# A change to a kernel

A Trainium2 kernel in raw Bass for eight cores. Each change is traced through the code before it is run; then its result is given, and at the end why.

## The inputs

From the reference program:

~~~python
D_MODEL = 2048
BATCH = 8
SEQ = 2048
DEPTH = 1
HEAD_DIM = 64
MIX_WIDTH = D_MODEL
DIFF_WIDTH = MIX_WIDTH // 2
DIFF_HEADS = DIFF_WIDTH // (2 * HEAD_DIM)
SWA_WIDTH = MIX_WIDTH - DIFF_WIDTH
SWA_Q_HEADS = SWA_WIDTH // HEAD_DIM
SWA_KV_HEADS = SWA_Q_HEADS // 4
SWA_GROUP = SWA_Q_HEADS // SWA_KV_HEADS
WINDOW = 128
Q_BLOCK = 128
D_FF = -(-8 * D_MODEL // (3 * 256)) * 256
RMS_EPS = 1e-5
DIFF_Q_COLS = DIFF_HEADS * 2 * HEAD_DIM
DIFF_K_COLS = DIFF_HEADS * 2 * HEAD_DIM
DIFF_V_COLS = DIFF_HEADS * 2 * HEAD_DIM
SWA_Q_COLS = SWA_Q_HEADS * HEAD_DIM
SWA_K_COLS = SWA_KV_HEADS * HEAD_DIM
SWA_V_COLS = SWA_KV_HEADS * HEAD_DIM
IN_COLS = DIFF_Q_COLS + DIFF_K_COLS + DIFF_V_COLS + SWA_Q_COLS + SWA_K_COLS + SWA_V_COLS
def setup_inputs(seed: int = 0) -> dict:
    key = jax.random.key(seed)
    ks = jax.random.split(key, 16)
    f32 = jnp.float32
    nrm = lambda k, shape, s: jax.random.normal(k, shape, f32) * s
    return {
        "x": nrm(ks[0], (BATCH, SEQ, D_MODEL), 1.0),
        "attn_norm_w": 1.0 + nrm(ks[1], (DEPTH, D_MODEL), 0.02),
        "w_in": nrm(ks[2], (DEPTH, D_MODEL, IN_COLS), D_MODEL ** -0.5),
        "lambda_q1": nrm(ks[3], (DEPTH, HEAD_DIM), 0.1),
        "lambda_k1": nrm(ks[4], (DEPTH, HEAD_DIM), 0.1),
        "lambda_q2": nrm(ks[5], (DEPTH, HEAD_DIM), 0.1),
        "lambda_k2": nrm(ks[6], (DEPTH, HEAD_DIM), 0.1),
        "subln_w": 1.0 + nrm(ks[7], (DEPTH, 2 * HEAD_DIM), 0.02),
        "sinks": nrm(ks[8], (DEPTH, SWA_Q_HEADS), 0.5),
        "w_out": nrm(ks[9], (DEPTH, MIX_WIDTH, D_MODEL), MIX_WIDTH ** -0.5),
        "ffn_norm_w": 1.0 + nrm(ks[10], (DEPTH, D_MODEL), 0.02),
        "w_gate": nrm(ks[11], (DEPTH, D_MODEL, D_FF), D_MODEL ** -0.5),
        "w_up": nrm(ks[12], (DEPTH, D_MODEL, D_FF), D_MODEL ** -0.5),
        "w_down": nrm(ks[13], (DEPTH, D_FF, D_MODEL), D_FF ** -0.5),
        "final_norm_w": 1.0 + nrm(ks[14], (D_MODEL,), 0.02),
    }
~~~

## The kernel

This version passes the check below. Parts that the changes do not touch are left out, as marked.

~~~python
import math
from dataclasses import dataclass, field
import numpy as np
import concourse.bass as bass
import concourse.mybir as mybir
from concourse.bass_utils import run_bass_kernel_spmd
F32 = mybir.dt.float32
BF16 = mybir.dt.bfloat16
AF = mybir.ActivationFunctionType
ALU = mybir.AluOpType
AX = mybir.AxisListType
S = 2048
D = 2048
NK = 16
GT = 512
EPS = 1e-5
LAMBDA_INIT = 0.8 - 0.6 * math.exp(-0.3 * 0)
SLOPE_D = [2.0 ** (-8.0 * (h + 1) / 8) for h in range(8)]
SLOPE_S = [2.0 ** (-8.0 * (h + 1) / 16) for h in range(16)]
NSLOT = 5
NOBF = 3
XAHEAD = 4
LAG = 2
THIRDS = [(0, 15), (15, 30), (30, 44)]
SPANS = [(t, 0, GT) for _ in range(2) for t in range(4)] + [(0, 0, GT), (1, 0, GT), (2, 0, GT),
                                                           (3, 0, 256), (3, 256, 384), (3, 384, GT)]
NSPAN = len(SPANS)
UNITS = ([("d", h) for h in range(7, 1, -1)] + [("w", c, i) for c in range(2) for i in range(4)]
         + [("d", 1), ("d", 0)])
KBUF = [0, 1, 0, 1, 0, 1] + [0] * 4 + [1] * 4 + [0, 1]
VBUF = [0, 0, 1, 1, 0, 0] + [1] * 8 + [0, 0]
VSET = {4: 2, 6: 4, 14: 3}
def heads_of(u):
    return [u[1], u[1]] if u[0] == "d" else [8 * u[1] + u[2], 8 * u[1] + 4 + u[2]]
def chunk_of(u):
    return u[1] if u[0] == "d" else 8 + 4 * u[1] + u[2]
def qk_columns():
    cols = [np.arange(128) + h * 128 for h in range(8)]
    cols += [np.arange(128) + 1024 + h * 128 for h in range(8)]
    for c in range(2):
        for i in range(4):
            a, b = 8 * c + i, 8 * c + 4 + i
            cols.append(np.concatenate([np.arange(64) + 3072 + a * 64, np.arange(64) + 3072 + b * 64]))
    cols += [np.arange(128) + 4096 + c * 128 for c in range(2)]
    return cols
def v_columns():
    cols = [np.concatenate([np.arange(128) + 2048 + h * 128 for h in (a, a - 1)]) for a in (7, 5, 3, 1)]
    return cols + [np.arange(256) + 4352]
def out_rows():
    rows = [np.arange(1024)]
    for c in range(2):
        for i in range(4):
            for hd in (8 * c + i, 8 * c + 4 + i):
                rows.append(1024 + hd * 64 + np.arange(64))
    return np.concatenate(rows)
@dataclass
class Dense:
    kind: str
    a: int
    tg: int
    pieces: list
    unit: int = 0
    count: int = 16
    cost: float = 1.0
    first: bool = False
    k0: int = 0
    bank: int = 0
    cols: tuple = (0, GT)
    sid: int = -1
    seq: int = 0
@dataclass
class Item:
    job: int
    mms: list
    exps: list
    blocks: list
    masks: list
    first: bool = False
    last: bool = False
BIAS_G = [(h, dd) for h in range(7, 1, -1) for dd in range(-3, 13)]
BIAS_D = [(0, h, d) for h in (1, 0) for d in range(5)] + [(1, h, d) for h in range(16) for d in range(2)]
BIAS_AT = {("g",) + b: n for n, b in enumerate(BIAS_G)}
BIAS_AT.update({b: len(BIAS_G) + n for n, b in enumerate(BIAS_D)})
NBIAS = len(BIAS_AT)
def far(h, d):
    return d > 0 and SLOPE_D[h] * (128 * (d - 1) + 1) > 124.0
def items_of(u, g, job):
    T0 = 4 * g
    out = []
    if u[0] == "d" and u[1] >= 2:
        h = u[1]
        for kt in range(T0):
            nq = sum(not far(h, T0 + j - kt) for j in range(4))
            if nq:
                b = BIAS_AT["g", h, T0 - kt]
                out.append(Item(job, [(kt, 0, nq, 0)], [(0, nq * 128, (b, b))],
                                [(kt, q, q * 128) for q in range(nq)], []))
        b = [BIAS_AT["g", h, -j] for j in range(4)]
        out.append(Item(job, [(T0, 0, 4, 0)], [(0, 512, (b[0], b[0]))],
                        [(T0, q, q * 128) for q in range(4)], [(0, 1, "C")]))
        out.append(Item(job, [(T0 + 1, 1, 3, 0), (T0 + 3, 3, 1, 384)],
                        [(0, 384, (b[1], b[1])), (384, 128, (b[3], b[3]))],
                        [(T0 + 1, q, (q - 1) * 128) for q in (1, 2, 3)] + [(T0 + 3, 3, 384)],
                        [(0, 1, "C"), (384, 1, "C")]))
        out.append(Item(job, [(T0 + 2, 2, 2, 0)], [(0, 256, (b[2], b[2]))],
                        [(T0 + 2, q, (q - 2) * 128) for q in (2, 3)], [(0, 1, "C")]))
    else:
        hd = heads_of(u)
        ds = range(2) if u[0] == "w" else [d for d in range(16) if not far(u[1], d)]
        for d in ds:
            qs = [q for q in range(4) if T0 + q - d >= 0]
            if not qs:
                continue
            b = tuple(BIAS_AT[int(u[0] == "w"), x, d] for x in hd)
            mask = [(qs[0] * 128, len(qs), "C")] if d == 0 else [(qs[0] * 128, len(qs), "P")] if u[0] == "w" else []
            out.append(Item(job, [(T0 + q - d, q, 1, q * 128) for q in qs], [(qs[0] * 128, len(qs) * 128, b)],
                            [(T0 + q - d, q, q * 128) for q in qs], mask))
    out[0].first = True
    out[-1].last = True
    return out
class Plan:
    def __init__(self):
        self.steps = []
        self.groups = []
        self.items = []
        self.jobs = []
        self.pieces = []
        self.piece_last = []
        self.slot = []
        self.slot_turn = []
        self.empty = {"q": 0, "k": 0, "v": 0, "x2": 0, "g": 0, "u": 0}
        self.banks = list(range(8))
        self.turn = 0
        self.rest = []
        self.done = 0
        self.build()
    def step(self, *s):
        self.steps.append(s)
    def bank(self):
        b = self.banks[self.turn % len(self.banks)]
        self.turn += 1
        return b
    def piece(self, *p):
        self.pieces.append(p)
        self.piece_last.append(-1)
        r = len(self.pieces) - 1
        slot = r if r <= NSLOT else (r - 1) % NSLOT
        self.slot.append(slot)
        self.slot_turn.append(self.slot[:r].count(slot) + 1)
        return r
    def follower(self, r):
        return None if r == NSLOT else r + NSLOT + (1 if r < NSLOT else 0)
    def begin(self, grp):
        n = len(self.groups)
        self.groups.append(grp)
        grp.bank = self.bank()
        grp.first = any(self.piece_last[r] < 0 for r in grp.pieces)
        kind = {"o": "x2", "d": "x2"}.get(grp.kind, grp.kind)
        self.empty[kind] += 1
        grp.seq = self.empty[kind]
        for r in grp.pieces:
            self.piece_last[r] = n
        return n
    def projections(self, units):
        out = []
        for n in units:
            u = UNITS[n]
            first_of_c = u[0] == "w" and u[2] == 0
            qrow = u[1] if u[0] == "d" else 16 + 4 * u[1] + u[2]
            r = self.piece("wi", qrow)
            out += [Dense("q", qrow, tg, [r], n) for tg in range(4)]
            if u[0] == "d" or first_of_c:
                krow = 8 + u[1] if u[0] == "d" else 24 + u[1]
                r = self.piece("wi", krow)
                out += [Dense("k", krow, tg, [r], n) for tg in range(4)]
            if n in VSET:
                rs = [self.piece("wv", VSET[n], half) for half in range(2)]
                out += [Dense("v", VSET[n], tt, rs, n, count=32, cost=0.5) for tt in range(8)]
        return out
    def whole(self, grp, empty=True):
        n = self.begin(grp)
        self.step("mm", n, 0, grp.count)
        if empty:
            self.step("ev", n)
        self.release(n)
        return n
    def release(self, n):
        for r in self.groups[n].pieces:
            if r in self.final and self.final[r] == id(self.groups[n]):
                if self.follower(r) is not None:
                    self.step("ld", self.follower(r))
    def stretch(self, groups):
        assert not self.rest
        self.rest = groups
        for grp in groups:
            for r in grp.pieces:
                self.final[r] = id(grp)
    def fill(self, cost):
        self.owed += cost
        while self.rest and self.owed >= 0.5:
            grp = self.rest[0]
            if self.done == 0:
                self.current = self.begin(grp)
            k = min(grp.count - self.done, max(1, int(self.owed / grp.cost + 0.5)))
            self.step("mm", self.current, self.done, self.done + k)
            self.owed -= k * grp.cost
            self.done += k
            if self.done == grp.count:
                self.rest.pop(0)
                self.done = 0
                self.step("ev", self.current)
                self.release(self.current)
                self.after_group()
    def after_group(self):
        for f in self.hooks:
            f()
    def flush(self):
        self.fill(1e6)
        self.owed = 0.0
    def run_jobs(self, jobs, reserve):
        lists = []
        for (n, g) in jobs:
            j = len(self.jobs)
            its = items_of(UNITS[n], g, j)
            first = len(self.items) + sum(len(x) for x in lists)
            lists.append(its)
            self.jobs.append((n, g, first, first + len(its) - 1))
        total = sum(len(x) for x in lists)
        work = sum((grp.count - (self.done if i == 0 else 0)) * grp.cost for i, grp in enumerate(self.rest))
        each = max(0.0, work - reserve * len(jobs)) / total
        boundary = min(reserve, work / len(jobs))
        for its in lists:
            for it in its:
                self.items.append(it)
                i = len(self.items) - 1
                self.step("qk", i)
                if i >= 1 and self.items[i - 1].masks:
                    self.step("mk", i - 1)
                self.fill(each / 2)
                self.later()
                if i >= LAG:
                    self.pv(i - LAG, boundary)
                self.fill(each / 2)
                self.rest_of_output()
    def pv(self, i, boundary):
        if self.items[i].first:
            self.fill(boundary)
        self.step("pv", i)
        if self.items[i].last:
            j = self.items[i].job
            self.step("f1", j)
            self.half_done.append(j)
            self.due.append([1, j])
    def rest_of_output(self):
        while self.half_done:
            self.step("f1b", self.half_done.pop(0))
    def later(self):
        for d in list(self.due):
            d[0] -= 1
            if d[0] < 0:
                self.due.remove(d)
                self.step("f2", d[1])
                self.step("tr", d[1])
    def drain(self, last_masks=True):
        n = len(self.items)
        if self.items[n - 1].masks:
            self.step("mk", n - 1)
        for i in range(n - LAG, n):
            self.fill(3)
            self.later()
            self.pv(i, 6)
            self.fill(3)
            self.rest_of_output()
        for _ in range(3):
            self.fill(3)
            self.later()
    def build(self):
        self.final = {}
        self.owed = 0.0
        self.due = []
        self.hooks = []
        self.half_done = []
        self.opening()
        self.banks, self.turn = [0, 1], 0
        nu = len(UNITS)
        for s in range(nu - 2):
            self.stretch(self.projections([s + 1]))
            self.run_jobs([(s, g) for g in range(4)], 12 if UNITS[s][0] == "d" else 6)
            self.flush()
        p = self.projections([nu - 1])
        self.stretch([p[4 * (i % 2) + i // 2] for i in range(8)])
        kept = self.rest[-2:]
        self.rest = self.rest[:-2]
        self.run_jobs([(nu - 2, g) for g in range(4)] + [(nu - 1, 0), (nu - 1, 1)], 6)
        self.flush()
        self.rest = kept
        self.run_jobs([(nu - 1, 2)], 12)
        self.flush()
        self.outproj_a(nu)
        self.outproj_b()
        self.ffn(0)
        self.ffn(1)
    def opening(self):
        q, k = self.piece("wi", UNITS[0][1]), self.piece("wi", 8 + UNITS[0][1])
        v = [[self.piece("wv", a, half) for half in range(2)] for a in range(2)]
        for r in range(NSLOT + 1):
            self.step("ld", r)
        waiting = []
        for tg in range(4):
            gq, gk = Dense("q", UNITS[0][1], tg, [q]), Dense("k", 8 + UNITS[0][1], tg, [k])
            gv = [Dense("v", a, 2 * tg + i, v[a], 2 * a, count=32, cost=0.5) for a in range(2) for i in range(2)]
            if tg == 3:
                for grp in (gq, gk, gv[1], gv[3]):
                    for r in grp.pieces:
                        self.final[r] = id(grp)
            self.step("x", tg, 0)
            if tg:
                self.step("rb", tg - 1)
            for n in waiting[:2]:
                self.step("ev", n)
            self.step("x", tg, 1)
            for n in waiting[2:]:
                self.step("ev", n)
            waiting = [self.begin(gq), self.begin(gk)]
            for i in range(NK):
                for n in waiting:
                    self.step("mm", n, i, i + 1)
            for n in waiting:
                self.release(n)
            waiting.append(self.whole(gv[0], False))
            self.step("S", tg, self.bank())
            waiting.append(self.whole(gv[1], False))
            self.step("B", tg, self.bank())
            waiting += [self.whole(x, False) for x in gv[2:]]
        self.step("rb", 3)
        for n in waiting:
            self.step("ev", n)
    def outproj_a(self, nu):
        self.step("xa", 0)
        while self.due:
            self.later()
        for d in range(1, XAHEAD):
            self.step("xa", d)
        groups = []
        for d in range(NK):
            r = self.piece("wo", d)
            groups += [Dense("o", d, tg, [r], sid=4 + tg) for tg in range(2)]
        groups[:6] = groups[0:6:2] + groups[1:6:2]
        for grp in groups:
            for r in grp.pieces:
                self.final[r] = id(grp)
        self.hooks = [self.square_last, self.next_x]
        self.sums = []
        self.rest = groups[:12]
        self.run_jobs([(nu - 1, 3)], 12)
        self.drain()
        self.flush()
        self.banks = list(range(8))
        self.step("wide")
        self.rest = groups[12:]
        for _ in range(3):
            self.fill(8)
            self.later()
        self.flush()
        self.step("xb")
        self.sums_out()
        self.hooks = []
        assert not self.due
    def next_x(self):
        grp = self.groups[-1]
        if grp.tg == 1 and grp.a + XAHEAD < NK:
            self.step("xa", grp.a + XAHEAD)
    def square_last(self):
        grp = self.groups[-1]
        self.step("sq", grp.sid, grp.a)
        self.sums_out()
        if grp.a:
            self.sums.append((grp.sid, grp.a))
    def sums_out(self):
        while self.sums:
            self.step("ac", *self.sums.pop(0))
    def outproj_b(self):
        groups = []
        for d in range(NK):
            r = self.piece("wo", d)
            groups += [Dense("o", d, tg, [r], sid=4 + tg) for tg in (2, 3)]
        self.stretch(groups)
        h2 = [(tg, k) for tg in (0, 1) for k in range(NK)]
        for n in range(32):
            self.fill(16)
            self.square_last()
            if n in (1, 2):
                self.step("S", 4 + n - 1, self.bank())
            if n in (3, 4):
                self.step("B", 4 + n - 3, self.bank())
            for _ in range(2):
                if n >= 4 and h2 and (h2[0][0] == 0 or n >= 5):
                    self.step("h2", *h2.pop(0))
            if n >= 3:
                self.step("xl", n + 5)
        self.sums_out()
        assert not h2
    def ffn(self, half):
        tgs = (2 * half, 2 * half + 1)
        n = 0
        h2 = [(tg, k) for k in range(NK) for tg in (2, 3)] if half == 0 else []
        fo = [(8 + tg, d) for d in range(NK) for tg in (0, 1)] if half == 1 else []
        sid = 6 if half == 0 else 8
        for j in range(3):
            if half == 0:
                self.step("rl", j)
        count = 0
        for t, (f0, f1) in enumerate(THIRDS):
            for f in range(f0, f1):
                for kind in ("g", "u"):
                    r = self.piece("w" + kind, f)
                    self.final[r] = 0
                    pair = [Dense(kind, f, tg, [r]) for tg in tgs]
                    self.final[r] = id(pair[1])
                    for grp in pair:
                        self.whole(grp)
                        count += 1
                        if count in (2, 3):
                            self.step("S", sid + count - 2, self.bank())
                        if count in (5, 6):
                            self.step("B", sid + count - 5, self.bank())
                        if count > 6 and h2:
                            self.step("h2", *h2.pop(0))
                            if len(h2) >= 3:
                                self.step("rl", 32 - len(h2) + 2)
                        if count > 6 and fo:
                            self.step("fo", *fo.pop(0))
                            if len(fo) % 2 == 0:
                                self.step("xr", 15 - len(fo) // 2)
                if half == 1 and t == 2 and f % 2:
                    self.step("lw", (f - f0) // 2)
            self.sums = []
            if half == 1 and t == 2:
                self.last_third()
                break
            for d in range(NK):
                r = self.piece("wd", d, t)
                pair = [Dense("d", d, tg, [r], count=f1 - f0, k0=t, sid=8 + tg) for tg in tgs]
                self.final[r] = id(pair[1])
                for grp in pair:
                    self.whole(grp)
                    if t == 2:
                        self.square_last()
            self.sums_out()
    def last_third(self):
        for d in range(7, NK):
            self.step("lw", d)
        fo = []
        for sid in range(10, NSPAN):
            tg, c0, c1 = SPANS[sid]
            for d in range(NK):
                self.whole(Dense("d", d, tg, [], count=14, k0=2, cols=(c0, c1), sid=sid))
                self.square_last()
                if sid > 10 and d == 1:
                    self.step("S", sid - 1, self.bank())
                if sid > 10 and d == 3:
                    self.step("B", sid - 1, self.bank())
                    fo += [(sid - 1, x) for x in range(NK)]
                if fo:
                    self.step("fo", *fo.pop(0))
                if fo and sid == 12:
                    self.step("fo", *fo.pop(0))
            self.sums_out()
        for f in fo:
            self.step("fo", *f)
        self.step("S", NSPAN - 1, self.bank())
        self.step("B", NSPAN - 1, self.bank())
        for d in range(NK):
            self.step("fo", NSPAN - 1, d)
def build_nc():
    nc = bass.Bass("TRN2", target_bir_lowering=False)
    PE, ACT, DVE, POOL, SP = nc.tensor, nc.scalar, nc.vector, nc.gpsimd, nc.sync
    plan = Plan()
    steps, groups, items, jobs, pieces = plan.steps, plan.groups, plan.items, plan.jobs, plan.pieces
    def din(name, shape):
        return nc.dram_tensor(name, shape, F32, kind="ExternalInput").ap()
    xT = din("xT", [D, S])
    wi = din("wi", [26, 128, 2048])
    wv = din("wv", [5, 2, 128, 2048])
    wo = din("wo", [16, 128, 2048])
    wg = din("wg", [44, 128, 2048])
    wu = din("wu", [44, 128, 2048])
    wd = din("wd", [16, 128, 44 * 128])
    params = din("params", [128, 448])
    out = nc.dram_tensor("out", [D, S], F32, kind="ExternalOutput").ap()
    x2s = nc.dram_tensor("x2s", [32, 128, GT], F32, kind="Internal").ap()
    out_k = out.rearrange("(k p) n -> p k n", p=128)
    xT_k = xT.rearrange("(k p) n -> p k n", p=128)
    base = 16512
    at_a, at_b = base, base + 65536
    at_c = at_b + 65536
    at_e = at_c + 46592
    at_d = at_e + 8192
    at_f = at_d + NSLOT * 4096
    def at(name, shape, dt, offset):
        return nc.alloc_sbuf_tensor_at(name, shape, dt, offset=offset)
    hT = at("hT", [128, NK, S], BF16, at_a)
    X2 = at("X2", [128, NK, 1024], F32, at_a)
    stage = [at(f"stage{i}", [128, NK, GT], F32, at_b + i * 32768) for i in range(2)]
    OB = at("OB", [128, NK, S], BF16, at_b)
    Qb = [at(f"Q{i}", [128, S], BF16, at_c + i * 4096) for i in range(2)]
    Kb = [at(f"K{i}", [128, S], BF16, at_c + 8192 + i * 4096) for i in range(2)]
    Vd = [at(f"Vd{i}", [128, 16, 2, 130], BF16, at_c + 16384 + i * 8448) for i in range(2)]
    Vs = at("Vs", [128, 16, 4, 66], BF16, at_c + 16384 + 8448)
    pT = at("pT", [128, 3, 2, GT], BF16, at_c + 33280)
    ost = at("ost", [128, 4, 128], F32, at_c + 39424)
    sqo = at("sqo", [128, 4, 128], F32, at_c + 41472)
    obf = at("obf", [128, NOBF, 4, 128], BF16, at_c + 43520)
    sq_in = at("sq_in", [128, 3, GT], F32, at_c + 33280)
    acc_in = [at(f"acc_in{i}", [128, GT], F32, at_c + 39424 + i * 2048) for i in range(2)]
    sqr = at("sqr", [128, 2, GT], F32, at_c)
    sg = at("sg", [128, 2, GT], F32, at_c + 4096)
    act = at("act", [128, 15, 1024], BF16, at_c + 8192)
    XS = at("XS", [128, 8, GT], F32, at_c + 16384)
    RS = at("RS", [128, 3, GT], F32, at_c + 39424)
    rbc = at("rbc", [128, 4, GT], F32, at_e)
    wr = at("wr", [128, NSLOT, 2048], BF16, at_d)
    wx = at("wx", [128, 2048], BF16, at_c + 4096)
    place = {"at": at_f}
    def const(name, shape, dt):
        n = 2 if dt == BF16 else 4
        for q in shape[1:]:
            n *= q
        t = at(name, shape, dt, place["at"])
        place["at"] += (n + 31) // 32 * 32
        return t
    ident = const("ident", [128, 128], BF16)
    identf = const("identf", [128, 128], F32)
    maskC = const("maskC", [128, 128], BF16)
    maskP = const("maskP", [128, 128], BF16)
    Tg = const("Tg", [128, 16], F32)
    Td = const("Td", [128, 5], F32)
    bias = const("bias", [128, NBIAS], F32)
    par = const("par", [128, 448], F32)
    sinkp = const("sinkp", [128, 16], F32)
    nw = par[:, 0:48].rearrange("p (a k) -> p a k", a=3)
    sinkbc = par[:, 48:64]
    sublnbc = par[:, 64:192]
    lam4 = par[:, 192:448].rearrange("p (a e) -> p a e", a=4)
    ones = const("ones", [128, 4], F32)
    nh = const("nh", [128, 4], F32)
    lsm = const("lsm", [128, 8], F32)
    nlam = const("nlam", [128, 1], F32)
    vv = const("vv", [128, NSPAN, 4], F32)
    rst = const("rst", [128, NSPAN, 4], F32)
    rr = const("rr", [128, 2, 4], F32)
    rn = const("rn", [128, 4], F32)
    ssq = const("ssq", [128, 4], F32)
    vq = const("vq", [128, 4], F32)
    rq = const("rq", [128, 4], F32)
    den = const("den", [128, 2, 4], F32)
    rden = const("rden", [128, 2, 4], F32)
    assert place["at"] <= 16481 + 212863, place["at"]
    ps = nc.alloc_psum_tensor("ps", [128, 8, GT], F32)
    def sem(name):
        return nc.alloc_semaphore(name)
    s_set_pool, s_set_dve, s_set_act = sem("s_set_pool"), sem("s_set_dve"), sem("s_set_act")
    s_par = sem("s_par")
    s_x = [[sem(f"s_x{i}{q}") for q in range(4)] for i in range(2)]
    s_w = [sem(f"s_w{i}") for i in range(NSLOT + 1)]
    s_wl = [sem(f"s_wl{d}") for d in range(NK)]
    s_xa = [sem(f"s_xa{d}") for d in range(NK)]
    s_xl = [sem(f"s_xl{i}") for i in range(8)]
    s_xt = [sem(f"s_xt{i}") for i in range(8)]
    s_rl = [sem(f"s_rl{i}") for i in range(3)]
    s_st = [sem(f"s_st{d}") for d in range(NK)]
    s_sl = sem("s_sl")
    s_dg = sem("s_dg")
    s_qk = sem("s_qk")
    s_pv = sem("s_pv")
# ... lines 576 to 600 left out
    for it in items:
        e = []
        for m in range(2):
            ne += len(it.exps)
            e.append(ne)
        exp_end.append(e)
        nm += 1 if it.masks else 0
        mk_end.append(nm)
    for j, (n, g, a, b) in enumerate(jobs):
        if UNITS[n][0] == "d":
# ... lines 611 to 615 left out
    for s in steps:
        if s[0] == "ev":
            grp = groups[s[1]]
            kind = {"k": "q", "d": "o"}.get(grp.kind, grp.kind)
            seq[kind] += 1
            grp.seq = seq[kind]
            if kind == "q":
                qk_ready[grp.kind, grp.a, grp.tg] = grp.seq
            if grp.kind == "o" or grp.kind == "d" and grp.k0 == 2:
                x2_at[grp.sid, grp.a] = grp.seq
            if kind == "v":
# ... lines 627 to 631 left out
    def q_row(u):
        return u[1] if u[0] == "d" else 16 + 4 * u[1] + u[2]
    def k_row(u):
        return 8 + u[1] if u[0] == "d" else 24 + u[1]
    def v_set(u):
        return (7 - u[1]) // 2 if u[0] == "d" else 4
    def v_block(n, kt, m):
        u = UNITS[n]
        if u[0] == "d":
            return Vd[VBUF[n]][:, kt, 1 - u[1] % 2, :]
        return Vs[:, kt, 2 * u[1] + m, :]
    def pv_place(n, m, q):
        if UNITS[n][0] == "w":
            return 5 + m, q * 66
        return (5 + m, q * 130) if q < 3 else (7, m * 130)
    def tile_of(tg, d, c0=0, c1=GT):
        return X2[:, d, tg % 2 * GT + c0:tg % 2 * GT + c1]
    def acc_of(sid):
        tg, c0, c1 = SPANS[sid]
        return acc_in[tg % 2][:] if sid < 4 else rbc[:, 2 + tg % 2, c0:c1]
    def rbc_of(sid):
        tg, c0, c1 = SPANS[sid]
        return rbc[:, tg if sid < 4 else tg % 2, c0:c1]
    def kept(d, f):
        return OB[:, d % 8 * 2 + f // 7, d // 8 * 1024 + f % 7 * 128:d // 8 * 1024 + (f % 7 + 1) * 128]
    def score_bank(i, m):
        return 2 + (2 * i + m) % 3
    def slot(r):
        s = plan.slot[r]
        return wr[:, s, :] if s < NSLOT else wx[:]
    def turned(j):
        return s_tr[j % NOBF], 64 * (j // NOBF + 1)
    def pe_program():
        freed = [None] * 8
        st = {"x2": 0, "glu": 0, "third": -1}
        def take(b, sem_, value):
            if freed[b] is not None:
                PE.wait_ge(*freed[b])
            freed[b] = (sem_, value)
        def inputs(n, grp, i):
            if grp.kind == "q" and grp.unit == 0:
                PE.wait_ge(s_hT, grp.tg * 16 + i + 1)
            if grp.kind == "o" and i == 0 and grp.a == 0:
                last_j = len(jobs) - 4 + grp.tg
                for j in range(last_j - NOBF + 1, last_j + 1):
                    PE.wait_ge(*turned(j))
            if grp.kind == "g" and i == 0 and grp.a == 0:
                PE.wait_ge(s_h2, 16 * (grp.tg + 1) if grp.tg < 2 else 64)
            if grp.kind == "d" and i == 0 and st["third"] != (grp.tg // 2, grp.k0):
                PE.wait_ge(s_glu, st["glu"] - 2)
            if grp.kind == "d" and i == grp.count - 1 and st["third"] != (grp.tg // 2, grp.k0):
                PE.wait_ge(s_glu, st["glu"])
                st["third"] = (grp.tg // 2, grp.k0)
        def dense(n, a, b):
            grp = groups[n]
            if a == 0:
                take(grp.bank, n_sum[grp.kind], grp.seq)
                if not grp.pieces and grp.sid == 10:
                    PE.wait_ge(s_wl[grp.a], 32)
                if grp.first:
                    for r in grp.pieces:
                        PE.wait_ge(s_w[plan.slot[r]], 16 * plan.slot_turn[r])
            for i in range(a, b):
# ... lines 695 to 702 left out
                else:
# ... lines 704 to 706 left out
                    ins = PE.matmul(out=ps[:, grp.bank, c0:c1],
                                    lhsT=w[:, i * 128:(i + 1) * 128] if grp.pieces else kept(grp.a, i),
                                    rhs=rhs[:, i, c + c0:c + c1], start=(i == 0), stop=(i == grp.count - 1))
                if i == grp.count - 1:
                    ins.then_inc(s_dg, 1)
            if grp.kind == "u" and b == grp.count:
                st["glu"] += 1
        def scores(i):
# ... lines 715 to 733 left out
        def values(i):
# ... lines 735 to 737 left out
            if it.first:
# ... lines 739 to 744 left out
                st["opened"] = set()
                if u[0] == "w" and jobs[it.job - 1][0] != n and UNITS[n - 1][0] == "d":
                    PE.wait_ge(s_von, 3)
            if it.masks:
# ... lines 749 to 760 left out
        def sums(sid, b):
            acc = acc_of(sid)
            n = (SPANS[sid][2] - SPANS[sid][1]) // 128
            take(b, s_v, sid + 1)
            PE.wait_ge(s_ac, ac_done[sid])
            for j in range(n):
                ins = PE.matmul(out=ps[:, b, j:j + 1], lhsT=acc[:, j * 128:(j + 1) * 128], rhs=ones[:, 0:1],
                                start=(j == 0), stop=True, skip_group_check=True)
            ins.then_inc(s_S, 1)
        def spread(sid, b):
            take(b, s_rb, sid + 1)
            PE.wait_ge(s_rs, sid + 1)
            for j in range((SPANS[sid][2] - SPANS[sid][1]) // 128):
                ins = PE.matmul(out=ps[:, b, j * 128:(j + 1) * 128],
                                lhsT=rst[:, sid, j:j + 1].broadcast_to([128, 128]), rhs=identf[:],
                                start=(j == 0), stop=True, skip_group_check=True)
            ins.then_inc(s_B, 1)
# ... lines 778 to 795 left out
    def act_program():
        st = {"ring": 0}
        b_at = {}
        def exps(i):
            it = items[i]
            if i == 0:
                ACT.wait_ge(s_ac, 60)
            if i >= 3:
                ACT.wait_ge(s_pv, i - 2)
            for m in range(2):
                ACT.wait_ge(s_qk, 2 * i + m + 1)
                for (col, nc_, b) in it.exps:
                    ACT.activation(out=pT[:, i % 3, m, col:col + nc_], in_=ps[:, score_bank(i, m), col:col + nc_],
                                   func=AF.Exp, scale=0.125, bias=bias[:, b[m]:b[m] + 1]).then_inc(s_exp, 1)
        def square(sid, k, src):
            if k == 0:
                if sid >= 2:
                    ACT.wait_ge(s_S, min(sid - 1, 10))
                dst = acc_of(sid)
            else:
# ... lines 816 to 822 left out
        def empty(n):
            grp = groups[n]
            if grp.kind == "v":
                ACT.wait_ge(s_dg, n + 1)
# ... lines 827 to 843 left out
        def rstd_out(sid):
            ACT.wait_ge(s_B, sid + 1)
            if sid in (4, 5):
                ACT.wait_ge(s_qke, 104)
            elif sid in (6, 7):
                ACT.wait_ge(s_h2, 32)
            elif sid in (8, 9):
                ACT.wait_ge(s_h2, 64)
            elif sid >= 10:
                ACT.wait_ge(s_fo, 32)
            ACT.activation(out=rbc_of(sid), in_=ps[:, b_at[sid], 0:SPANS[sid][2] - SPANS[sid][1]],
                           func=AF.Copy).then_inc(s_rb, 1)
        def constants():
            ACT.wait_ge(s_set_dve, 4)
            ACT.activation(out=lsm[:, 2:4], in_=lsm[:, 0:2], func=AF.Exp).then_inc(s_set_act, 1)
            ACT.wait_ge(s_set_pool, 12)
            for h in range(16):
                ACT.activation(out=sinkp[:, h:h + 1], in_=Td[:, 0:1], func=AF.Exp, scale=SLOPE_S[h],
                               bias=sinkbc[:, h:h + 1]).then_inc(s_set_act, 1)
# ... lines 863 to 885 left out
    def dve_program():
        st = {"sq": 0, "ac": 0, "dch": 0, "h2": 0, "x2": {}}
        sq_at = {}
        def chained(ins):
            ins.then_inc(s_dch, 1)
            st["dch"] += 1
        def add_square(sid, k):
            DVE.wait_ge(s_sq, sq_at[sid, k])
            if st["ac"]:
                DVE.wait_ge(s_ac, st["ac"])
            r = st["ac"]
            acc = acc_of(sid)
            src = sq_in[:, r % 3, :] if sid < 4 else sqr[:, r % 2, SPANS[sid][1]:SPANS[sid][2]]
            st["ac"] += 1
            DVE.tensor_tensor(out=acc, in0=acc, in1=src, op=ALU.add).then_inc(s_ac, 1)
        def prepare(tg, half):
# ... lines 902 to 910 left out
            if half:
                for k in range(7, NK):
                    add_square(tg, k)
        def empty(n):
            grp = groups[n]
            if grp.kind in ("v", "g"):
                return
# ... lines 918 to 934 left out
            else:
                if grp.kind == "o" and grp.tg >= 2:
                    j = 2 * grp.a + grp.tg - 2
                    DVE.wait_ge(s_xl[j % 8], 16 * (j // 8 + 1))
# ... lines 939 to 984 left out
        def head_squares(j):
            DVE.wait_ge(s_fr, j + 1)
            chained(DVE.tensor_tensor(out=sqo[:], in0=ost[:], in1=ost[:], op=ALU.mult))
            DVE.wait_ge(s_dch, st["dch"])
            chained(DVE.tensor_reduce(out=ssq[:], in_=sqo[:], axis=AX.X, op=ALU.add))
            DVE.wait_ge(s_dch, st["dch"])
            DVE.tensor_scalar(out=vq[:], in0=ssq[:], scalar1=1.0 / 128, scalar2=EPS, op0=ALU.mult,
                              op1=ALU.add).then_inc(s_vq, 1)
# ... lines 993 to 1007 left out
        def normalised(j):
            DVE.wait_ge(s_rq, diff_seq[j])
            if j >= NOBF:
                DVE.wait_ge(*turned(j - NOBF))
            for q in range(4):
                ins = DVE.scalar_tensor_tensor(out=obf[:, j % NOBF, q, :], in0=ost[:, q, :], scalar=rq[:, q:q + 1],
                                               in1=sublnbc, op0=ALU.mult, op1=ALU.mult)
            ins.then_inc(s_obf, 1)
# ... lines 1016 to 1029 left out
        def final(sid, d):
            tg, c0, c1 = SPANS[sid]
            if d == 0:
                DVE.wait_ge(s_rb, sid + 1)
            DVE.wait_ge(s_x2, x2_at[sid, d])
            dst = tile_of(tg, d, c0, c1)
            DVE.scalar_tensor_tensor(out=dst, in0=dst, scalar=nw[:, 2, d:d + 1], in1=rbc_of(sid),
                                     op0=ALU.mult, op1=ALU.mult).then_inc(s_fo, 1)
# ... lines 1038 to 1103 left out
    def pool_program():
        st = {"set": 0}
        def made(ins):
            ins.then_inc(s_set_pool, 1)
            st["set"] += 1
        def selected(tile, op, fill, base_, pattern, cm):
            POOL.wait_ge(s_set_pool, st["set"])
            made(POOL.affine_select(out=tile[:], in_=tile[:], compare_op=op, fill=fill, base=base_, pattern=pattern,
                                    channel_multiplier=cm))
        def source(name, a, *more):
            if name == "wi":
                return wi[a], 2048
            if name == "wv":
                return wv[a, more[0]], 2048
            if name == "wd":
                f0, f1 = THIRDS[more[0]]
                return wd[a][:, f0 * 128:f1 * 128], (f1 - f0) * 128
            return {"wo": wo, "wg": wg, "wu": wu}[name][a], 2048
        def load(r):
            if r >= len(pieces):
                return
            if r > NSLOT:
                POOL.wait_ge(s_dg, plan.piece_last[before[r]] + 1)
            src, n = source(*pieces[r])
            POOL.dma_start(out=slot(r)[:, 0:n], in_=src).then_inc(s_w[plan.slot[r]], 16)
        def load_kept(d):
            if d == 0:
                POOL.wait_ge(s_dg, last_in[0] + 1)
            if d == 8:
                POOL.wait_ge(s_dg, last_in[1] + 1)
            for h in range(2):
                f0 = (THIRDS[2][0] + 7 * h) * 128
                c = d // 8 * 1024
                POOL.dma_start(out=OB[:, d % 8 * 2 + h, c:c + 896], in_=wd[d][:, f0:f0 + 896]).then_inc(s_wl[d], 16)
        before = {plan.follower(r): r for r in range(len(pieces))}
        last_in = [max(n for n, grp in enumerate(groups) if grp.kind == "u" and grp.tg // 2 == h) for h in range(2)]
        load(0)
        load(1)
# ... lines 1142 to 1161 left out
        last3 = max(b for (n, g, a, b) in jobs if n == 3)
        first4 = min(j for j, (n, g, a, b) in enumerate(jobs) if n == 4)
        for s in steps:
            if s[0] == "ld" and s[1] > NSLOT:
                load(s[1])
            elif s[0] == "S":
# ... lines 1168 to 1181 left out
    def sp_program():
        st = {"fo": 0, "sq": 64}
        sq_at = {}
        def x_load(tg):
            if tg == 1:
                SP.wait_ge(s_w[3], 16)
            if tg >= 2:
                SP.wait_ge(s_hT, 16 * (tg - 1))
                SP.wait_ge(s_sq, 16 * (tg - 1))
            for q in range(4):
                SP.dma_start(out=stage[tg % 2][:, 4 * q:4 * q + 4, :],
                             in_=xT_k[:, 4 * q:4 * q + 4, tg * GT:(tg + 1) * GT]).then_inc(s_x[tg % 2][q], 16)
        def second_half_x(j):
            d, tg = j // 2, 2 + j % 2
            if j >= 8:
                SP.wait_ge(s_xt[j % 8], 16 * (j // 8))
                SP.wait_ge(s_sq, sq_at[(j - 8) // 2, 2 + j % 2])
            SP.dma_start(out=XS[:, j % 8, :],
                         in_=xT[d * 128:(d + 1) * 128, tg * GT:(tg + 1) * GT]).then_inc(s_xl[j % 8], 16)
        SP.dma_start(out=par[:], in_=params).then_inc(s_par, 16)
        x_load(0)
        for tg in range(1, 4):
            x_load(tg)
        for s in steps:
            if s[0] == "xa":
                d = s[1]
                if d == 0:
# ... lines 1209 to 1256 left out
            elif s[0] == "xr":
                d = s[1]
                SP.wait_ge(s_st[d], 32)
                SP.dma_start(out=X2[:, d, :].rearrange("p (t n) -> p t n", t=2),
                             in_=x2s[2 * d:2 * d + 2].rearrange("j p n -> p j n")).then_inc(s_xa[d], 16)
        for d in range(NK):
            SP.wait_ge(s_st[d], 32)
        SP.wait_ge(s_sl, 16 * (16 * (NSPAN - 12) + 4 * 2))
# ... lines 1265 to 1270 left out
_NC_CACHE = {}
def kernel(x, attn_norm_w, w_in, lambda_q1, lambda_k1, lambda_q2, lambda_k2, subln_w, sinks, w_out,
# ... lines 1273 to 1276 left out
    def by_column(w, cols):
        return w[:, cols].reshape(-1, 128, len(cols)).transpose(1, 0, 2).reshape(128, -1)
# ... lines 1279 to 1281 left out
    shared = {
# ... lines 1283 to 1288 left out
        "params": f(np.concatenate([w.reshape(16, 128).T for w in norms] + [np.tile(v, (128, 1)) for v in small], axis=1)),
# ... lines 1290 to 1297 left out
~~~

## The check

Each version is built for the chip and then run in the instruction-level simulator with its race detector on. The run must end, and the outputs must be finite and agree with the reference within bounds. A version can fail by a data race, a semaphore race, a deadlock, NaN or inf, wrong values, a read of memory that it has not written, or a refusal by the build. The simulator fills memory that was never written with NaN and refuses most reads of bytes that still belong to an earlier tile. The race detector takes semaphore waits and drains, with what follows from them, as order. Queue order serves between TensorE's matmuls and transposes, except in the row-tile case below; on another engine it does not order a compute instruction's write after an earlier compute instruction's read, whatever the distance. It also counts as data races, when nothing orders them, two engines on one PSUM bank and 32-partition quadrant, reads included; two matmuls from different row tiles of one tiling mode into one bank and quadrant; and two Pool instructions in which different Q7 cores both read or both write the same 16 partitions, the cores being counted from each operand's start partition. A wait on an engine's compute instruction covers its earlier compute instructions. Most reads of SBUF or PSUM bytes last written under another tensor's name are refused, padding included.

## Change 1, to the kernel above

~~~diff
--- before.py
+++ after.py
@@ -250,7 +250,7 @@
             j = self.items[i].job
             self.step("f1", j)
             self.half_done.append(j)
-            self.due.append([1, j])
+            self.due.append([self.patience, j])
     def rest_of_output(self):
         while self.half_done:
             self.step("f1b", self.half_done.pop(0))
@@ -280,6 +280,7 @@
         self.due = []
         self.hooks = []
         self.half_done = []
+        self.patience = 1
         self.opening()
         self.banks, self.turn = [0, 1], 0
         nu = len(UNITS)
@@ -289,14 +290,10 @@
             self.flush()
         p = self.projections([nu - 1])
         self.stretch([p[4 * (i % 2) + i // 2] for i in range(8)])
-        kept = self.rest[-2:]
-        self.rest = self.rest[:-2]
+        kept = self.rest.pop()
         self.run_jobs([(nu - 2, g) for g in range(4)] + [(nu - 1, 0), (nu - 1, 1)], 6)
         self.flush()
-        self.rest = kept
-        self.run_jobs([(nu - 1, 2)], 12)
-        self.flush()
-        self.outproj_a(nu)
+        self.outproj_a(nu, kept)
         self.outproj_b()
         self.ffn(0)
         self.ffn(1)
@@ -335,23 +332,22 @@
         self.step("rb", 3)
         for n in waiting:
             self.step("ev", n)
-    def outproj_a(self, nu):
-        self.step("xa", 0)
-        while self.due:
-            self.later()
-        for d in range(1, XAHEAD):
-            self.step("xa", d)
+    def outproj_a(self, nu, kept):
         groups = []
         for d in range(NK):
             r = self.piece("wo", d)
             groups += [Dense("o", d, tg, [r], sid=4 + tg) for tg in range(2)]
-        groups[:6] = groups[0:6:2] + groups[1:6:2]
+        groups[:8] = groups[0:8:2] + groups[1:8:2]
         for grp in groups:
             for r in grp.pieces:
                 self.final[r] = id(grp)
         self.hooks = [self.square_last, self.next_x]
         self.sums = []
-        self.rest = groups[:12]
+        self.asked = 0
+        self.patience = 0
+        self.rest = [kept] + groups[:3]
+        self.run_jobs([(nu - 1, 2)], 12)
+        self.rest += groups[3:12]
         self.run_jobs([(nu - 1, 3)], 12)
         self.drain()
         self.flush()
@@ -368,10 +364,14 @@
         assert not self.due
     def next_x(self):
         grp = self.groups[-1]
-        if grp.tg == 1 and grp.a + XAHEAD < NK:
-            self.step("xa", grp.a + XAHEAD)
+        want = 2 if grp.kind == "k" else grp.a + 3 if grp.tg == 0 else grp.a + 1 + XAHEAD
+        while self.asked < min(want, NK):
+            self.step("xa", self.asked)
+            self.asked += 1
     def square_last(self):
         grp = self.groups[-1]
+        if grp.sid < 0:
+            return
         self.step("sq", grp.sid, grp.a)
         self.sums_out()
         if grp.a:
~~~

### Trace

1. The hunks in order.
- `pv` appends `[self.patience, j]` to `due`. This moves when `f2` and `tr` are emitted (obf, ost, OB, s_obf, s_tr).
- `build` sets `patience = 1`, so everything before `outproj_a` is unchanged.
- `kept` becomes one group, the last of `rest`. Run (15,2) moves into `outproj_a`.
- `outproj_a` drops the early `xa` steps and the `while self.due` loop. It reorders the first eight `o` groups, sets `asked` and `patience = 0`, and overlaps `kept` plus three `o` groups with job (15,2). X2 lies over hT, and sqr over Q0. Banks stay [0, 1].
- `next_x` emits `xa` from a target count.
- `square_last` returns for `sid < 0`.

2. Which group is `kept`? `nu` is 16, and UNITS[15] is ("d", 0), which is not in VSET. So `p` holds q0..q3, k0..k3, and the stretch order is q0,k0,q1,k1,q2,k2,q3,k3. `pop()` removes k3, and q3 now runs in the earlier stretch of seven groups (cost 112).
Job counts: h=1 has slope 0.25 and d=0..4, giving 4+5+5+5 = 19 items. h=0 has slope 0.5 and d=0..2, giving 3 items per job. There are 25 items in that call, and each = (112-36)/25 = 3.04.
Before `qk` of item 19, the first of (15,0), the fills total 19*3.04 + 4*6, about 82, so five groups are complete: q0,k0,q1,k1,q2. Jobs (15,0) and (15,1) need only q0,k0,q1,k1. Job (15,2) needs k tiles up to 11 and follows the flush. Job (15,3) needs k3.

3. The run of (15,2) by hand. `rest` is k3 plus o(0,0), o(1,0), o(2,0), written o(d,tg), with work 64. each = (64-12)/3 = 17.33, halves 8.67, boundary 12.
First item: `qk`, then fill 8.67 gives k3 mm 0..9, with owed -0.33. Then `later`, then `pv` of the middle item of (15,1). The second fill leaves owed 8.33, so the remaining 7 matmuls run, then `ev`, `ld` and the hooks. With owed 1.33, o(0,0) issues one matmul.

4. Does that matmul wait for a transpose whose step comes later? At `grp.a == 0` PE waits `turned(j)` for `last_j = len(jobs) - 4 + grp.tg`, which is (15,0) and the two jobs before it.
The last `pv` of (15,0) is in the second item of (15,1), where `due` gets [1, j] under patience 1. The third item lowers it to 0. The first item of (15,2) takes it below zero, so `f2` and `tr` appear after that item's first fill. k3 is at 9 of 16 there, so o(0,0) follows in the second fill. The needed steps precede the wait.

5. The same question for tg 1. The last `pv` of (15,1) is in the second item of (15,2), with patience 0. Its `f1b` ends that item, and `f2`/`tr` come in the third item's `later`. o(0,1) is `groups[4]`, in `groups[3:12]` added for (15,3). The fills of (15,2) sum to 3*17.33+12 = 64, so nothing of tg 1 starts early. In (15,3) each = 132/3 = 44, and the first fill of 22 covers o(3,0) and then enters o(0,1), after the `tr` step of (15,1).

6. Does patience 0 put `f2` before `f1b`? In `run_jobs`, `pv` emits `f1`, `rest_of_output` emits `f1b` in the same iteration, and `later` fires in the next. `drain` has the order later, `pv`, fill, `rest_of_output`, so the last job gets `f1b` before the following `later`. `normalised` still waits `s_rq` and `turned(j - NOBF)`, which guards obf reuse and keeps two transfers on one `s_tr` slot apart. Parts of diff_output are unseen, but the printed step order is kept. `assert not self.due` holds: three more `later` calls follow the last `f1b`.

7. Does an x load overwrite hT while k3 reads it? X2[:, d, :] and hT row d are the same 4096 bytes per partition. Formerly `xa 0` followed the flush of q3 and k3. Now `next_x` emits xa 0 and xa 1 once `self.groups[-1]` is k3, after its `ev`. SP still needs a semaphore wait; the lines after `if d == 0:` are left out. Step order is preserved, k3 is still the last reader of hT, and the k3 group ends before any `o` group. A wait on the last projection, by s_dg or by s_qke at 104, would fit both orders. The printed lines show no fault here, though the wait itself cannot be read.

8. Are all sixteen `xa` emitted, each before its use? After k3: 2 asked. After o(0,0): 3. After o(1,0): 4. After o(2,0): 5. After o(3,0): 6. tg 1, a=0..3 gives 5,6,7,8, so 8 stand before o(4,0). o(5,1) gives 10, and o(11,1) gives 16. Each d is emitted once, before its group is emptied; distinct d rows and `s_xa[d]` prevent reuse. Only d 0 shows a special case, and SP queue order carries its wait to the rest.

9. Weights with four pieces held at once. Let o's piece d be r0+d; then q is r0-2 and k is r0-1. The follower is r+5: q3's release loads d3 and k3's release loads d4. Pieces d0..d4 fill five slots with no dependence on o groups. o(0,1) releases d0, which loads d5; o(5,0) comes after o(0,1) to o(3,1). `final` for each wo piece ends on its tg 1 group, since that one follows in the new list. The index list 0,2,4,6,1,3,5,7 neither loses nor repeats a group. Weight loads cannot starve.

10. Squares now begin during (15,2). `square(4, 0)` writes rbc[:,2] after `s_S >= 3`, satisfied by the opening. Squares with k > 0 use sqr, the bytes of Q0. Is Q0 still read? The index expression in scores is left out. Alternating buffers place unit 15 in Q1, and jobs of unit 15 already coexisted with sqr in (15,3). Unit 14's last scores precede (15,0), and ACT has waited `s_qk` for later items in `exps`; a wait on a TensorE instruction covers its earlier ones. The early write therefore has order.

11. sqr reuse: `sums_out` after each `sq` empties the previous add, so at most one lags over two buffers. `sid` runs 4 with d 0..3, then 5 with d 0..3, so every k=0 square precedes its adds. k3 has `sid` -1, and the early return keeps `SPANS[-1]` out of it.

12. PSUM. `o` groups keep banks 0 and 1 until `wide`, scores have 2..4, and values 5..7. `take` makes PE wait for the bank's previous emptying, by kind and seq. k3 and o(0,0) alternate banks; o(1,0) waits for k3's emptying. That emptying depends on nothing later. The Trainium skill's bank × quadrant rule is met by that wait.

13. Can the new PE wait form a cycle? o(0,0) waits for `tr` of (15,0). That needs DVE's `f2`, itself after earlier `pv`, and SP reaches `tr` before xa 0. DVE's emptying of o(0,0) needs xa 0, which needs k3, issued earlier on PE. Each printed dependence points to an earlier step.

14. No certain fault was found. The riskiest new access is X2's load over hT; its emission after k3 is printed, while SP's wait is not. The next is o(0,0) reading OB, closed by `PE.wait_ge(*turned(j))` with `tr` emitted before it. The forecast is a pass, with the remaining doubt in the unseen SP and ACT lines.

Verdict before the run: it passes the check (chance of passing: 80 in 100).

### Result

The version passed the check. It also gave the right result on a Trainium2 chip.

## Why change 1 passed

A near version deadlocked:

~~~text
DeadlockException: Deadlock detected!
simulate(): machine quiescent with 5 timeline(s) still parked — deadlock:
  Core 0: PE waits for SP, SP waits for DVE, DVE waits for PE.
  Core 0: PE is stuck at I-7628 (EventSemaphore, just before kernel.py:705): s_tr1 (Sem190) is 1280 and must be >= 1344. SP I-26836 (DmaTransposeAnt, kernel.py:1222) would add 16, but comes 1 instruction after I-26835, where SP is stuck; 3 more instructions would add to it.
[cut]
~~~

From that version to this one:

~~~diff
--- before.py
+++ after.py
@@ -251,5 +251,5 @@
             self.step("f1", j)
             self.half_done.append(j)
-            self.due.append([1, j])
+            self.due.append([self.patience, j])
     def rest_of_output(self):
         while self.half_done:
@@ -281,4 +281,5 @@
         self.hooks = []
         self.half_done = []
+        self.patience = 1
         self.opening()
         self.banks, self.turn = [0, 1], 0
@@ -337,5 +338,5 @@
             r = self.piece("wo", d)
             groups += [Dense("o", d, tg, [r], sid=4 + tg) for tg in range(2)]
-        groups[:6] = groups[0:6:2] + groups[1:6:2]
+        groups[:8] = groups[0:8:2] + groups[1:8:2]
         for grp in groups:
             for r in grp.pieces:
@@ -344,4 +345,5 @@
         self.sums = []
         self.asked = 0
+        self.patience = 0
         self.rest = [kept] + groups[:3]
         self.run_jobs([(nu - 1, 2)], 12)
~~~

The easiest place to break is group o(0,1). There `PE.wait_ge(*turned(j))` waits for jobs 59 to 61, and 64*(61//3+1) = 1344 on `s_tr1`, the value in the message.

In the near version job 61, (15,1), got `[1, j]` in the second item of (15,2), so its `f2`/`tr` steps came only in the first item of (15,3), after that item's first fill. With `groups[:6]` reordered, o(0,1) led that fill. 22 matmuls cover its 16, so its `ev` was emitted before `f2`. PE waited for the transposes on SP, SP likely for `s_obf`, and DVE, likely in the emptying of o(0,1), for PE. The message gives that cycle but names no DVE instruction.

Here `self.patience = 0` makes `later` emit `f2`/`tr` of job 61 in the third item of (15,2), before any tg 1 group. `groups[:8]` also puts o(3,0) first, so the fill of 22 gives o(0,1) only 6 matmuls and its `ev` follows in any case. By this count either edit alone would break the cycle (not run).

The rule comes from the code and the message: each engine runs its steps in emitted order, so a wait must not precede, through another engine's queue, the work it needs.

The trace in hindsight. The forecast was right. Step 5 decided it: patience 0 emits `f2`/`tr` of (15,1) in the third item of (15,2), and o(3,0) precedes o(0,1). Step 4 did the same for tg 0. Step 13 spelled out the wait cycle only for o(0,0), though the near version deadlocked at o(0,1).

Step 6 has a false count: "three more `later` calls follow the last `f1b`". There are six before the assert, three in `drain` and three after `wide`; its conclusion stands. Step 2 also undercounts: the `pv` of the first item of (13,3) falls in this call's first item and adds a fifth boundary fill, so the fills total 19*3.04 + 5*6, about 88; still exactly five groups are complete.

Steps 7 and 10 rested on left-out lines, SP's wait before `xa` 0 and the Q buffer index. The pass found no race there in the simulator, and the chip run gave right values.

To carry over. When output-projection groups are moved ahead to overlap attention jobs, compare for each group the emitted position of its `ev` with that of the `f2`/`tr` steps its PE wait needs. An engine that meets the `ev` first closes a cycle.
